# A change to a kernel

A Trainium2 kernel in Tile for eight cores. Each change is traced through the code before it is run; then its result is given, and at the end why.

## The inputs

From the reference program:

~~~python
D_MODEL = 1024
BATCH = 1
SEQ = 512
DEPTH = 1
LRU_HEADS = 8
LRU_BLOCK = D_MODEL // 8
D_LRU = LRU_HEADS * LRU_BLOCK
CONV_GROUPS = 4
D_CONV = CONV_GROUPS * (D_MODEL // 8)
D_MIX = D_LRU + D_CONV
D_IN = 2 * D_LRU + 3 * D_CONV
IN_SPLITS = (D_LRU, 2 * D_LRU, 2 * D_LRU + D_CONV, 2 * D_LRU + 2 * D_CONV)
LRU_CONV_W = 4
LRU_PADS = ((LRU_CONV_W - 1, 0), (0, LRU_CONV_W - 1))
LRU_C = 8.0
SHORT_CONV_W = 3
PEER_HEADS = 8
PEER_QDIM = 256
PEER_HALF = PEER_QDIM // 2
N_KEYS = 128
N_EXPERTS = N_KEYS * N_KEYS
PEER_TOPK = 16
PEER_CHUNK = 128
LN_EPS = 1e-5
RMS_EPS = 1e-6
ALPHA = (2.0 * DEPTH) ** 0.25
BETA = (8.0 * DEPTH) ** -0.25
kernel_name = "hymba_griffin_shortconv_peer_encoder_block"
_drawn_inputs = setup_float32
def setup_float32(seed: int = 0) -> dict:
    key = jax.random.key(0)
    ks = jax.random.split(key, 28)
    f32 = jnp.float32
    L = DEPTH
    def nrm(k, shape, scale):
        return jax.random.normal(k, shape, f32) * scale
    a0 = jax.random.uniform(ks[10], (L, 2, D_LRU), f32, minval=0.9, maxval=0.999)
    p = a0 ** (1.0 / LRU_C)
    lam = jnp.log(p) - jnp.log1p(-p)
    return {
        "x": nrm(ks[0], (BATCH, SEQ, D_MODEL), 1.0),
        "ln_emb_g": 1.0 + nrm(ks[1], (D_MODEL,), 0.02),
        "ln_emb_b": nrm(ks[2], (D_MODEL,), 0.02),
        "w_in": nrm(ks[3], (L, D_MODEL, D_IN), D_MODEL ** -0.5),
        "lru_conv_w": nrm(ks[4], (L, 2, LRU_CONV_W, D_LRU), LRU_CONV_W ** -0.5),
        "lru_conv_b": nrm(ks[5], (L, 2, D_LRU), 0.01),
        "lru_wa": nrm(ks[6], (L, 2, LRU_HEADS, LRU_BLOCK, LRU_BLOCK), LRU_BLOCK ** -0.5),
        "lru_ba": nrm(ks[7], (L, 2, D_LRU), 0.01),
        "lru_wx": nrm(ks[8], (L, 2, LRU_HEADS, LRU_BLOCK, LRU_BLOCK), LRU_BLOCK ** -0.5),
        "lru_bx": nrm(ks[9], (L, 2, D_LRU), 0.01),
        "lru_lambda": lam,
        "conv_w": nrm(ks[11], (L, SHORT_CONV_W, D_CONV), SHORT_CONV_W ** -0.5),
        "norm_lru_g": 1.0 + nrm(ks[12], (L, D_LRU), 0.02),
        "norm_conv_g": 1.0 + nrm(ks[13], (L, D_CONV), 0.02),
        "w_out": nrm(ks[14], (L, D_MIX, D_MODEL), BETA * D_MIX ** -0.5),
        "ln1_g": 1.0 + nrm(ks[15], (L, D_MODEL), 0.02),
        "ln1_b": nrm(ks[16], (L, D_MODEL), 0.02),
        "peer_wq": nrm(ks[17], (L, D_MODEL, PEER_HEADS * PEER_QDIM), D_MODEL ** -0.5),
        "peer_k1": nrm(ks[18], (L, N_KEYS, PEER_HALF), PEER_HALF ** -0.5),
        "peer_k2": nrm(ks[19], (L, N_KEYS, PEER_HALF), PEER_HALF ** -0.5),
        "peer_u": nrm(ks[20], (L, N_EXPERTS, D_MODEL), D_MODEL ** -0.5),
        "peer_v": nrm(ks[21], (L, N_EXPERTS, D_MODEL), BETA),
        "ln2_g": 1.0 + nrm(ks[22], (L, D_MODEL), 0.02),
        "ln2_b": nrm(ks[23], (L, D_MODEL), 0.02),
    }
def setup_float32(seed=0):
    import zlib
    import numpy as np
    out = dict(_drawn_inputs(seed))
    spreads = {}
    factors = {'lru_ba': 20.279, 'lru_bx': 6.741, 'norm_conv_g': 2.694, 'ln2_g': 7.967, 'ln2_b': 8.217}
    for name, (base, spread) in spreads.items():
        noise = np.random.default_rng([zlib.crc32(name.encode()), seed]).standard_normal(out[name].shape)
        drawn = base * np.exp(spread * noise) if base else spread * noise
        out[name] = __import__('jax').numpy.asarray(drawn.astype(out[name].dtype))
    for name, factor in factors.items():
        out[name] = (out[name] * factor).astype(out[name].dtype)
    return out
def setup_inputs():
    return {k: jnp.asarray(v).astype(jnp.bfloat16) for k, v in setup_float32(0).items()}
~~~

## The kernel

This version passes the check below. Parts that the changes do not touch are left out, as marked.

~~~python
from contextlib import ExitStack
import concourse.bass as bass
import concourse.tile as tile
from concourse import mybir
from concourse.masks import make_identity
AF = mybir.ActivationFunctionType
ALU = mybir.AluOpType
AX = mybir.AxisListType
F32 = mybir.dt.float32
BF = mybir.dt.bfloat16
I32 = mybir.dt.int32
U32 = mybir.dt.uint32
# ... lines 13 to 31 left out
def kernel(tc, ins, outs):
    nc = tc.nc
    out = outs[0]
    V, A, P, T = nc.vector, nc.scalar, nc.gpsimd, nc.tensor
    pid = nc.sync.partition_id()
    D = nc.sync.dma_start
    es = ExitStack()
    es.enter_context(tc.manual_schedule())
    P0 = es.enter_context(tc.sbuf_pool(name="p0", bufs=1))
    PS = es.enter_context(tc.psum_pool(name="ps", bufs=2))
    def mm(name):
        return PS.tile([128, 512], F32, name=name, tag="mm", bufs=4)
    def sm(name):
        return PS.tile([128, 512], F32, name=name, tag="sm", bufs=2)
    def tp(name, n=1024):
        return PS.tile([128, n], BF, name=name, tag="tp", bufs=2)
    identf = P0.tile([128, 128], F32, name="identf")
    identb = P0.tile([128, 128], BF, name="identb")
    onesf = P0.tile([128, 128], F32, name="onesf")
    onesb = P0.tile([128, 1], BF, name="onesb")
    mhalf = P0.tile([128, 8], F32, name="mhalf")
    sel64 = P0.tile([128, 64], BF, name="sel64")
    f64 = P0.tile([128, 64], F32, name="f64")
    f32_ = P0.tile([128, 32], F32, name="f32")
    f16 = P0.tile([128, 16], F32, name="f16")
    pair2 = P0.tile([128, 2, 64], F32, name="pair2")
    pair4 = P0.tile([128, 4, 32], F32, name="pair4")
    sel32 = P0.tile([128, 32], BF, name="sel32")
    iotaI = P0.tile([128, 128], I32, name="iotaI")
    iota16 = P0.tile([128, 16], BF, name="iota16")
    hmask = P0.tile([128, 2], BF, name="hmask")
    yr = P0.tile([128, 8, 64], BF, name="yr")
    ycr = P0.tile([64, 8, 64], BF, name="ycr")
    str_ = P0.tile([128, 8, 2], F32, name="str")
    H1T = P0.tile([128, 8, 8, 64], BF, name="H1T")
    UT = P0.tile([128, 16, 8, 128], BF, name="UT")
    h1 = P0.tile([128, 512], F32, name="h1")
    hT = P0.tile([128, 2, 8, 64], BF, name="hT")
    h1c = P0.tile([128, 4, 256], F32, name="h1c")
    g2 = P0.tile([128, 256], BF, name="g2")
    b2 = P0.tile([128, 256], BF, name="b2")
    kk = P0.tile([128, 2, 128], BF, name="kk")
    kT = P0.tile([128, 2, 128], BF, name="kT")
    rq = es.enter_context(tc.sbuf_pool(name="wqp", bufs=1, side="right"))
    wq = rq.tile([128, 8, 2048], BF, name="wq")
    wqf = wq[:].rearrange("p a c -> p (a c)")
    rs = ExitStack()
    W = rs.enter_context(tc.sbuf_pool(name="wp", bufs=1, side="right"))
    g1 = W.tile([128, 512], BF, name="g1")
    b1 = W.tile([128, 512], BF, name="b1")
    wol = W.tile([128, 8, 1024], BF, name="wol")
    woc = W.tile([64, 8, 1024], BF, name="woc")
    hres = W.tile([128, 512], F32, name="hres")
    e1 = ExitStack()
    E = e1.enter_context(tc.sbuf_pool(name="early", bufs=1))
    make_identity(nc, identf[:])
    V.tensor_copy(identb[:], identf[:])
    VG = E.tile([16, 128], BF, name="VG")
    VR = E.tile([21, 128], BF, name="VR")
    xt = E.tile([128, 4, 1024], BF, name="xt")
    win = E.tile([128, 8, 448], BF, name="win")
    wiv = ins["w_in"][0].rearrange("(a p) c -> p a c", p=128)
    def x_load(i):
        D(out=xt[:, i, :], in_=ins["x"][0, i * 128:(i + 1) * 128, :])
    D(out=VG[0:8, :], in_=ins["ln_emb_g"][:].rearrange("(r c) -> r c", r=8))
    D(out=VG[8:16, :], in_=ins["ln_emb_b"][:].rearrange("(r c) -> r c", r=8))
    x_load(0)
    x_load(1)
    D(out=win[:, :, 0:128], in_=wiv[:, :, bass.ds(pid * 128, 128)])
    x_load(2)
    x_load(3)
    V.memset(VR[:], 0.0)
    D(out=VR[0:8, :], in_=ins["lru_conv_w"][0].rearrange("d k c -> (d k) c"))
    for n, off in enumerate((2560, 3072)):
        D(out=win[:, :, 256 + n * 64:320 + n * 64], in_=wiv[:, :, bass.ds(pid * 64 + off, 64)])
    D(out=VR[8:10, :], in_=ins["lru_conv_b"][0])
    D(out=VR[10:12, :], in_=ins["lru_ba"][0])
    D(out=VR[12:14, :], in_=ins["lru_bx"][0])
    D(out=VR[14:16, :], in_=ins["lru_lambda"][0])
    D(out=VR[16:17, :], in_=ins["norm_lru_g"][:, :])
    D(out=VR[17:20, 0:64], in_=ins["conv_w"][0])
    D(out=VR[20:21, 0:64], in_=ins["norm_conv_g"][:, :])
    wa = E.tile([128, 2, 128], BF, name="wa")
    wx = E.tile([128, 2, 128], BF, name="wx")
    D(out=wa[:], in_=ins["lru_wa"][0].rearrange("d h i j -> i (d h) j"))
    D(out=wx[:], in_=ins["lru_wx"][0].rearrange("d h i j -> i (d h) j"))
    D(out=win[:, :, 128:256], in_=wiv[:, :, bass.ds(pid * 128 + 1024, 128)])
    D(out=win[:, :, 384:448], in_=wiv[:, :, bass.ds(pid * 64 + 2048, 64)])
# ... lines 120 to 126 stand in the diff
        D(out=un[j], in_=ins["peer_u"][0, j * 128:(j + 1) * 128, :])
    def u_tile(j, eng):
        ps = tp("ups")
        for dt in range(8):
            T.transpose(ps[:, dt * 128:(dt + 1) * 128], un[j][:, dt * 128:(dt + 1) * 128], identb[:])
        src = ps[:].rearrange("p (a b) -> p a b", a=8)
        if eng is A:
            A.copy(UT[:, j, :, :], src)
        else:
            V.tensor_copy(UT[:, j, :, :], src)
        if j % 2 and j < NW:
            q_load(j // 2, 0)
        if j == NW - 1:
            for dt in range(NW // 2, 8):
                q_load(dt, 0)
            for dt in range(8):
                q_load(dt, 1)
# ... lines 144 to 164 stand in the diff
        return t[:, dt, :].rearrange("p (g n c) -> p g n c", g=2, n=2)[:, :, n, :]
    def q_load(dt, n):
        D(out=q_cols(wq[:], dt, n), in_=q_cols(wqv, dt, n))
    V.memset(onesf[:], 1.0)
    V.memset(onesb[:], 1.0)
    V.memset(mhalf[:], -0.5)
    P.iota(iotaI[:], [[1, 128]], base=0, channel_multiplier=0)
    P.iota(iota16[:], [[1, 16]], base=0, channel_multiplier=0, allow_small_or_imprecise_dtypes=True)
    P.memset(h1c[:], 0.0)
    warm = P0.tile([128, 2], F32, name="warm")
    V.memset(warm[:], 1.0)
    A.activation(warm[:, 0:1], warm[:, 1:2], AF.Sqrt)
    V.tensor_tensor(f64[:], identf[:, 0:64], identf[:, 64:128], ALU.add)
    V.tensor_tensor(f32_[:], f64[:, 0:32], f64[:, 32:64], ALU.add)
    V.tensor_tensor(f16[:], f32_[:, 0:16], f32_[:, 16:32], ALU.add)
    V.tensor_copy(sel64[:], f64[:])
    V.memset(sel32[:], 0.0)
    V.tensor_copy(sel32[:, 0:16], f16[:])
    V.tensor_scalar(pair2[:], f64[:].unsqueeze(1).to_broadcast([128, 2, 64]), 0.5, None, ALU.mult)
    V.tensor_scalar(pair4[:], f32_[:].unsqueeze(1).to_broadcast([128, 4, 32]), 0.25, None, ALU.mult)
# ... lines 185 to 192 stand in the diff
    V.tensor_scalar(GB[:, :, 2], vps[:, 0:8], -1.0, None, ALU.mult)
    V.tensor_scalar(GB[:, :, 3], vps[:, 0:8], -1.0, None, ALU.mult)
    V.tensor_copy(GB[:, :, 4], vps[:, 8:16])
    V.tensor_copy(gb16[:], vps[:, 0:8])
    ones2 = E.tile([5, 128], BF, name="ones2")
    V.memset(ones2[:], 0.0)
    V.memset(ones2[0:2, :], 1.0)
    wg = E.tile([128, 8, 448], BF, name="wg")
    def wscale(c0, n):
        P.tensor_tensor(wg[:, :, c0:c0 + n], win[:, :, c0:c0 + n],
                        gb16[:].unsqueeze(2).to_broadcast([128, 8, n]), ALU.mult)
    wscale(0, 128)
    wscale(256, 128)
    mv = E.tile([128, 4, 2], F32, name="mv")
    xT = E.tile([128, 8, 512], BF, name="xT")
    for i in range(4):
        ps = tp("xps")
        for dt in range(8):
            T.transpose(ps[:, dt * 128:(dt + 1) * 128], xt[:, i, dt * 128:(dt + 1) * 128], identb[:])
        A.copy(xT[:, :, i * 128:(i + 1) * 128], ps[:].rearrange("p (a b) -> p a b", a=8))
        st = E.tile([128, 2, 6], F32, name="st", bufs=2)
# ... lines 214 to 219 stand in the diff
    A.activation(std[:], ve[:], AF.Sqrt)
    st5 = E.tile([128, 4, 5], BF, name="st5")
    V.tensor_copy(st5[:, :, 2], mv[:, :, 0])
    V.tensor_tensor(st5[:, :, 3], mv[:, :, 0], st5[:, :, 2], ALU.subtract)
    rstd = E.tile([128, 4], F32, name="rstd")
    V.reciprocal(rstd[:], std[:])
    V.tensor_copy(st5[:, :, 0], rstd[:])
    V.tensor_tensor(st5[:, :, 1], rstd[:], st5[:, :, 0], ALU.subtract)
    V.tensor_copy(st5[:, :, 4], std[:])
    CB = E.tile([5, 448], BF, name="CB")
    rowsb = E.tile([5, 512], BF, name="rowsb")
    Rb = E.tile([128, 512], F32, name="Rb")
    def cproj(c0, n):
        ps = sm("cps")
# ... lines 234 to 303 stand in the diff
    uu = th[:, 2:4, :]
    hh = a2
    pri = []
    for d in range(2):
        ps = mm("ri")
# ... lines 309 to 340 stand in the diff
    ys = E.tile([128, 8, 64], BF, name="ys")
    ysq = E.tile([128, 512], BF, name="ysq")
    V.tensor_tensor(yl[:], hh[:, 0, :], hh[:, 1, :], ALU.add)
    V.scalar_tensor_tensor(ys[:].rearrange("p a b -> p (a b)"), yl[:], col(16), gl[:], ALU.mult, ALU.mult)
    col1 = tc.collective(replica_groups=GROUPS, shared_outs=[yr[:], ycr[:], str_[:], H1T[:]], sems=4)
# ... lines 346 to 358 stand in the diff
        for j in range(8):
            T.matmul(o[:, 2 * j:2 * j + 1], ysq[:, j * 64:(j + 1) * 64], onesb[:], start=True, stop=True)
    for n in range(2):
        o = sps[n * 64:(n + 1) * 64, :]
        for j in range(8):
            T.matmul(o[:, 2 * j + 1:2 * j + 2], ycq[:, j * 64:(j + 1) * 64], onesb[0:64, :], start=True, stop=True)
    sts = E.tile([128, 8, 2], F32, name="sts")
    V.tensor_copy(sts[:], sps[:, 0:16].rearrange("p (a b) -> p a b", a=8))
    inc_s = cc.remote_dma_broadcast_einops(str_[:], sts[:], remote_sem=sst, rearrange="R p S f -> S p R f")
# ... lines 368 to 398 stand in the diff
    A.copy(kT[:], kps[:, 0:256].rearrange("p (a b) -> p a b", a=2))
    e1.close()
    L = es.enter_context(tc.sbuf_pool(name="late", bufs=1, reuse_waits="tile"))
    ACTT = L.tile([128, 16, 512], BF, name="ACTT")
# ... lines 403 to 410 stand in the diff
        for n in range(2):
            T.matmul(pc[n * 64:(n + 1) * 64, :], ycr[:, r, :], woc[:, r, n * 512:(n + 1) * 512], start=r == 0, stop=r == 7)
    for r in range(8):
        for n in range(2):
            T.matmul(pl[n * 64:(n + 1) * 64, :], yr[:, r, :], wol[:, r, n * 512:(n + 1) * 512], start=r == 0, stop=r == 7)
    st2 = W.tile([128, 2], F32, name="st2")
    V.tensor_reduce(st2[:], str_[:].rearrange("p r k -> p k r"), AX.X, ALU.add)
    V.tensor_scalar(st2[:, 0:1], st2[:, 0:1], 1.0 / 1024, 1e-6, ALU.mult, ALU.add)
    V.tensor_scalar(st2[:, 1:2], st2[:, 1:2], 1.0 / 512, 1e-6, ALU.mult, ALU.add)
# ... lines 420 to 434 stand in the diff
    V.scalar_tensor_tensor(hi[:], h1[:], rr, b1[:], ALU.mult, ALU.add)
    V.scalar_tensor_tensor(h1[:], h1[:], rr, b1[:], ALU.mult, ALU.add)
    V.tensor_tensor(lo[:], h1[:], hi[:], ALU.subtract)
    for w, src in enumerate((hi, lo)):
        ps = tp("hps")
        for k in range(4):
            T.transpose(ps[:, k * 128:(k + 1) * 128], src[:, k * 128:(k + 1) * 128], identb[:])
# ... lines 442 to 447 stand in the diff
    P.iota(iota[:], [[1, 128], [0, 16]], base=0, channel_multiplier=0, allow_small_or_imprecise_dtypes=True)
    for q in range(4):
        for ch in range(4):
            o = (q // 2) * 64 + ch * 16
            D(out=h1c[q * 32:q * 32 + 16, ch, :], in_=h1[o:o + 16, (q % 2) * 256:(q % 2) * 256 + 256])
    bcast(g2, ins["ln2_g"][0], 4)
    bcast(b2, ins["ln2_b"][0], 4)
    def v_load(q):
        A.dma_start(out=VV[:, q * 2:(q + 1) * 2, :],
                    in_=ins["peer_v"][0, q * 256:(q + 1) * 256, :].rearrange("(a p) d -> p a d", p=128))
    rs.close()
    M = es.enter_context(tc.sbuf_pool(name="mid", bufs=1, side="right", reuse_waits="tile"))
    Yr = M.tile([128, 4, 1024], BF, name="Yr")
    FIN = M.tile([128, 4, 8, 256], BF, name="FIN")
    qhi = M.tile([128, 1024], BF, name="qhi")
    qlo = M.tile([128, 1024], BF, name="qlo")
    S = M.tile([128, 8, 128], F32, name="S")
    vv = M.tile([128, 8, 16], F32, name="vv")
    ii = M.tile([128, 8, 16], I32, name="ii")
    i_f = M.tile([128, 8, 16], BF, name="i_f")
    cd = M.tile([128, 4, 112], F32, name="cd")
    tv = M.tile([128, 4, 16], F32, name="tv")
    def q_part(qp, b):
        h4, hf = b // 2, b % 2
# ... lines 472 to 479 stand in the diff
        s = slice(n * 512, (n + 1) * 512)
        A.copy(qhi[:, s], qp[:])
        V.tensor_tensor(qlo[:, s], qp[:], qhi[:, s], ALU.subtract)
    def scores(n):
        ps = mm("sc")
        for b in range(4):
            o = (n * 4 + b) * 128
            T.matmul(ps[:, b * 128:(b + 1) * 128], qhi[:, o:o + 128], kT[:, b % 2, :], start=True, stop=False)
            T.matmul(ps[:, b * 128:(b + 1) * 128], qlo[:, o:o + 128], kT[:, b % 2, :], start=False, stop=True)
        V.scalar_tensor_tensor(S[:, n * 4:(n + 1) * 4, :].bitcast(I32),
                               ps[:].rearrange("p (a b) -> p a b", a=4).bitcast(I32), -128,
                               iotaI[:].unsqueeze(1).to_broadcast([128, 4, 128]), ALU.bitwise_and, ALU.bitwise_or)
    def topk1(n):
        for b in range(n * 4, n * 4 + 4):
            V.max(vv[:, b, 0:8], S[:, b, :])
            V.match_replace(S[:, b, :], vv[:, b, 0:8], S[:, b, :], NEG)
            V.max(vv[:, b, 8:16], S[:, b, :])
    def topk2(n):
        hs = slice(n * 2, n * 2 + 2)
        v1, v2 = vv[:, n * 4:n * 4 + 4:2, :], vv[:, n * 4 + 1:n * 4 + 4:2, :]
        V.tensor_tensor(cd[:, hs, 0:64].rearrange("p h (a b) -> p h a b", a=4),
                        v1[:, :, 0:4].unsqueeze(3).to_broadcast([128, 2, 4, 16]),
                        v2.unsqueeze(2).to_broadcast([128, 2, 4, 16]), ALU.add)
        V.tensor_tensor(cd[:, hs, 64:112].rearrange("p h (a b) -> p h a b", a=12),
                        v1[:, :, 4:16].unsqueeze(3).to_broadcast([128, 2, 12, 4]),
                        v2[:, :, 0:4].unsqueeze(2).to_broadcast([128, 2, 12, 4]), ALU.add)
        V.scalar_tensor_tensor(cd[:, hs, :].bitcast(I32), cd[:, hs, :].bitcast(I32), -128,
                               iotaI[:, 0:112].unsqueeze(1).to_broadcast([128, 2, 112]),
                               ALU.bitwise_and, ALU.bitwise_or)
        for h in range(n * 2, n * 2 + 2):
            V.max(tv[:, h, 0:8], cd[:, h, :])
            V.match_replace(cd[:, h, :], tv[:, h, 0:8], cd[:, h, :], NEG)
            V.max(tv[:, h, 8:16], cd[:, h, :])
    qp = [mm("q0"), mm("q1")]
    for b in range(4):
        q_part(qp[0], b)
    q_split(qp[0], 0)
    q_part(qp[1], 4)
    q_part(qp[1], 5)
    scores(0)
    topk1(0)
    q_part(qp[1], 6)
    q_part(qp[1], 7)
    q_split(qp[1], 1)
    col2 = tc.collective(replica_groups=GROUPS, shared_outs=[Gr[:], Yr[:], FIN[:]], sems=12)
    cc = col2.__enter__()
    sems = cc.sems
    def act(j, parts=()):
        ps = mm("ac")
        for dt in range(8):
            T.matmul(ps[:].rearrange("p (r t) -> p r t", r=8), UT[:, j, dt, :], H1T[:, :, dt, :],
                     start=dt == 0, stop=dt == 7)
            if dt % 4 == 3 and len(parts) > dt // 4:
                parts[dt // 4]()
        A.activation(ACTT[:, j, :], ps[:], AF.Gelu)
    A.activation(warm[:, 0:1], warm[:, 1:2], AF.Gelu)
    act(0)
    for q in range(8):
        v_load(q)
    scores(1)
# ... lines 540 to 547 stand in the diff
    ex = M.tile([128, 4, 16], F32, name="ex")
    V.tensor_tensor(ex[:], tv[:], tv[:, :, 0:1].to_broadcast([128, 4, 16]), ALU.subtract)
    A.activation(ex[:], ex[:], AF.Exp)
    pos_ = M.tile([128, 64], I32, name="pos")
    pos = pos_[:]
    V.tensor_scalar(pos, tv[:].rearrange("p h k -> p (h k)").bitcast(I32), 127, None, ALU.bitwise_and)
    s4 = M.tile([128, 64], I32, name="s4")
    s2_ = M.tile([128, 64], I32, name="s2")
    am = M.tile([128, 64], BF, name="am")
    bm = M.tile([128, 64], I32, name="bm")
    bmf = M.tile([128, 64], BF, name="bmf")
    V.tensor_scalar(s4[:], pos, 4, None, ALU.arith_shift_right)
    V.tensor_scalar(s2_[:], pos, 2, None, ALU.arith_shift_right)
    V.scalar_tensor_tensor(am[:], s2_[:], -12.0, s4[:], ALU.add, ALU.max)
    V.tensor_scalar(bm[:], pos, 64.0, 12.0, ALU.is_lt, ALU.mult)
    V.scalar_tensor_tensor(bm[:], bm[:], 3, pos, ALU.bitwise_or, ALU.bitwise_and)
    V.tensor_copy(bmf[:], bm[:])
    for w, (src, off) in enumerate(((am, 0), (bmf, 1))):
        eq = S[:].rearrange("p b k -> p (b k)").bitcast(BF)[:, w * 1024:w * 1024 + 1024].rearrange(
            "p (h k a) -> p h k a", h=4, k=16)
        V.tensor_tensor(eq, src[:].rearrange("p (h k) -> p h k", h=4).unsqueeze(3).to_broadcast([128, 4, 16, 16]),
                        iota16[:].unsqueeze(1).unsqueeze(1).to_broadcast([128, 4, 16, 16]), ALU.is_equal)
        V.tensor_tensor(eq, eq, i_f[:, off::2, :].unsqueeze(2).to_broadcast([128, 4, 16, 16]), ALU.mult)
        with nc.allow_low_precision(reason="sum with a single nonzero term, an integer below 128"):
            V.tensor_reduce(val[:, w, :].rearrange("p (h k) -> p h k", h=4), eq, AX.X, ALU.add)
    zz = M.tile([128, 4], F32, name="zz")
    V.tensor_reduce(zz[:], ex[:], AX.X, ALU.add)
    V.reciprocal(zz[:], zz[:])
    V.tensor_tensor(val[:, 2, :].rearrange("p (h k) -> p h k", h=4), ex[:],
                    zz[:].unsqueeze(2).to_broadcast([128, 4, 16]), ALU.mult)
# ... lines 578 to 585 stand in the diff
    ID = M.tile([128, 3, 64], BF, name="ID")
    V.tensor_copy(ID[:], ips[:, 0:192].rearrange("p (a b) -> p a b", a=3))
    def wqv_(o):
        return wqf[:, o * 2048:(o + 1) * 2048]
    onehot = {}
    def hot(ch):
        o1 = wqv_(ch % 2).rearrange("p (i t) -> p i t", t=16)
        o2 = wqv_(2 + ch % 2).rearrange("p (i t) -> p i t", t=16)
        ts = slice(ch * 16, (ch + 1) * 16)
        def bc(q):
            return ID[:, q, ts].unsqueeze(1).to_broadcast([128, 128, 16])
        V.tensor_tensor(o1, iota[:], bc(0), ALU.is_equal)
        V.tensor_tensor(o2, iota[:], bc(1), ALU.is_equal)
        V.tensor_tensor(o1, o1, bc(2), ALU.mult)
        onehot[ch] = (o1, o2)
    def gate_part(ch, t4):
        def run():
            o1, o2 = onehot[ch]
            gs = wqv_(4 + ch % 2).rearrange("p (c i t) -> p c i t", c=8, i=16)
            ps = sm("gp")
            for t in range(4):
                tt = t4 * 4 + t
                T.matmul(ps[:, t * 128:(t + 1) * 128], o2[:, :, tt], o1[:, :, tt], start=True, stop=True)
            A.copy(gs[:, :, :, t4 * 4:t4 * 4 + 4].rearrange("p c i t -> p t (c i)"),
                   ps[:].rearrange("p (t c) -> p t c", t=4))
        return run
    def gsend(ch):
        gs = wqv_(4 + ch % 2).rearrange("p (c f) -> p c f", c=8)
        return cc.remote_dma_broadcast_einops(Gr[:, ch, :, :], gs, remote_sem=sems[ch], rearrange="R p S f -> S p R f")
    def gwait(ch, inc):
        cc.wait_inc(sems[ch], inc, acquire=[Gr[:, ch, :, :]])
    gas = {}
    def gact(ch, half):
        if half == 0:
            gas[ch] = wqv_(6 + ch % 2).rearrange("p (j r t) -> p j r t", j=16, r=8)
        js = slice(half * 8, half * 8 + 8)
        V.tensor_tensor(gas[ch][:, js], Gr[:, ch, :, :].rearrange("p r (j t) -> p j r t", j=16)[:, js],
# ... lines 623 to 649 stand in the diff
        for j in range(j0, j1):
            for n in range(2):
# ... lines 652 to 661 stand in the diff
        pf = sm("pf")
        for q in range(4):
            T.matmul(pf[q * 32:(q + 1) * 32, 0:256], sel32[:], Yr[:, ch, q * 256:(q + 1) * 256], start=True, stop=True)
        x2 = M.tile([128, 256], F32, name="x2", bufs=2)
        V.scalar_tensor_tensor(x2[:], h1c[:, ch, :], ALPHA, pf[:, 0:256], ALU.mult, ALU.add)
        x2t[ch] = (x2, ln_moments(M, x2[:], f"l2{ch}"))
    def ln2b(ch):
        x2, m = x2t[ch]
        mu, rr = ln_finish(M, m, pair4, f"l2{ch}")
        V.scalar_tensor_tensor(x2[:], x2[:], mu, g2[:], ALU.subtract, ALU.mult)
        fo = M.tile([128, 256], BF, name="fo", bufs=2)
        V.scalar_tensor_tensor(fo[:], x2[:], rr, b2[:], ALU.mult, ALU.add)
        fin_inc[ch] = cc.remote_dma_broadcast_einops(FIN[:, ch, :, :], fo[:], remote_sem=sems[8 + ch],
                                                     repeat="R p f -> S p R f")
    ov = out[0].rearrange("(r c t) (q d) -> c q t r d", r=8, c=4, q=4)
    def store(ch):
        cc.wait_inc(sems[8 + ch], fin_inc[ch], acquire=[FIN[:, ch, :, :]])
        for q in range(4):
# ... lines 680 to 696 stand in the diff
    cc.wait_inc(sems[7], yinc, acquire=[Yr[:, 3, :]])
    ln2a(3)
    ln2b(3)
    store(3)
    col2.__exit__(None, None, None)
    es.close()
~~~

## The check

Each version is built for the chip and then run in the instruction-level simulator with its race detector on. The run must end, and the outputs must be finite and agree with the reference within bounds. A version can fail by a data race, a semaphore race, a deadlock, NaN or inf, wrong values, a read of memory that it has not written, or a refusal by the build. The simulator fills memory that was never written with NaN and refuses most reads of bytes that still belong to an earlier tile. Tile gives a tile its slot at its first write; tiles of one tag take their slots in the order in which the code first writes them, while other ready work may be reordered; a deadlock over slots is found when the kernel is built.

## Change 1, to the kernel above

~~~diff
--- before.py
+++ after.py
@@ -120,7 +120,7 @@
     def bcast(t, ap, q):
         n = 1024 // q
         D(out=t[:], in_=ap.rearrange("(q c) -> q c", q=q).unsqueeze(1).to_broadcast([q, 128 // q, n]))
-    NW = 13
+    NW = 12
     un = [wqf[:, j * 1024:(j + 1) * 1024] for j in range(NW)]
     un += [P0.tile([128, 1024], BF, name=f"un{b}")[:] for b in range(16 - NW)]
     def u_load(j):
@@ -144,21 +144,21 @@
     xo = E.tile([128, 512], BF, name="xo")
     g0 = E.tile([128, 512], BF, name="g0")
     b0 = E.tile([128, 512], BF, name="b0")
-    for j in range(6):
-        u_load(j)
+    for n in range(2):
+        D(out=xo[n * 64:(n + 1) * 64, :], in_=ins["x"][0, bass.ds(pid * 64, 64), n * 512:(n + 1) * 512])
     D(out=kk[:, 0, :], in_=ins["peer_k1"][0])
     D(out=kk[:, 1, :], in_=ins["peer_k2"][0])
-    D(out=woc[:], in_=ins["w_out"][0, 1024:1536, :].rearrange("(r p) d -> p r d", p=64))
-    for n in range(2):
-        D(out=xo[n * 64:(n + 1) * 64, :], in_=ins["x"][0, bass.ds(pid * 64, 64), n * 512:(n + 1) * 512])
     bcast(g0, ins["ln_emb_g"][:], 2)
     bcast(b0, ins["ln_emb_b"][:], 2)
+    bcast(g1, ins["ln1_g"][0], 2)
+    bcast(b1, ins["ln1_b"][0], 2)
+    for j in range(5):
+        u_load(j)
+    D(out=woc[:], in_=ins["w_out"][0, 1024:1536, :].rearrange("(r p) d -> p r d", p=64))
     for n in range(2):
         D(out=wol[:, n * 4:(n + 1) * 4, :],
           in_=ins["w_out"][0, n * 512:(n + 1) * 512, :].rearrange("(r p) d -> p r d", p=128))
-    bcast(g1, ins["ln1_g"][0], 2)
-    bcast(b1, ins["ln1_b"][0], 2)
-    for j in range(6, 16):
+    for j in range(5, 16):
         u_load(j)
     wqv = ins["peer_wq"][0].rearrange("(a p) c -> p a c", p=128)
     def q_cols(t, dt, n):
@@ -185,8 +185,35 @@
     V.memset(hmask[:], 0.0)
     V.memset(hmask[0:64, 0:1], 1.0)
     V.memset(hmask[64:128, 1:2], 1.0)
+    def ln_moments(pool, src, name):
+        st = pool.tile([128, 6], F32, name=name + "s")
+        V.bn_stats(st[:], src)
+        m = pool.tile([128, 2], F32, name=name + "m")
+        V.bn_aggr(m[:], st[:])
+        V.scalar_tensor_tensor(m[:, 1:2], m[:, 0:1], m[:, 0:1], m[:, 1:2], ALU.mult, ALU.add)
+        return m
+    def ln_finish(pool, m, pair, name):
+        ps = sm(name + "p")
+        T.matmul(ps[:, 0:2], pair[:].rearrange("p a b -> p (a b)"), m[:], start=True, stop=True)
+        r = pool.tile([128, 4], F32, name=name + "r")
+        V.tensor_copy(r[:, 0:2], ps[:, 0:2])
+        V.scalar_tensor_tensor(r[:, 2:3], r[:, 0:1], r[:, 0:1], r[:, 1:2], ALU.mult, ALU.subtract)
+        V.tensor_scalar(r[:, 2:3], r[:, 2:3], -1.0, 1e-5, ALU.mult, ALU.add)
+        A.activation(r[:, 2:3], r[:, 2:3], AF.Sqrt)
+        V.reciprocal(r[:, 3:4], r[:, 2:3])
+        return r[:, 0:1], r[:, 3:4]
+    def ln_stats(pool, src, pair, name):
+        return ln_finish(pool, ln_moments(pool, src, name), pair, name)
+    zt = P0.tile([128, 512], BF, name="zt")
+    V.memset(zt[:], 0.0)
+    def busy(n):
+        ps = sm("busy")
+        for _ in range(n):
+            T.matmul(ps[:], identb[:], zt[:], start=True, stop=True)
+    busy(3)
     vps = tp("vps")
     T.transpose(vps[:, 0:16], VG[:], identb[0:16, 0:16])
+    busy(2)
     GB = E.tile([128, 8, 5], BF, name="GB")
     gb16 = E.tile([128, 8], BF, name="gb16")
     V.memset(GB[:], 0.0)
@@ -214,6 +241,8 @@
         for s in range(2):
             V.bn_stats(st[:, s, :], xt[:, i, s * 512:(s + 1) * 512])
         V.bn_aggr(mv[:, i, :], st[:])
+        if i == 1:
+            busy(6)
     ve = E.tile([128, 4], F32, name="ve")
     V.tensor_scalar(ve[:], mv[:, :, 1], 1e-5, None, ALU.add)
     std = E.tile([128, 4], F32, name="std")
@@ -234,70 +263,73 @@
         for dt in range(8):
             T.matmul(ps[0:5, 0:n], GB[:, dt, :], win[:, dt, c0:c0 + n], start=dt == 0, stop=dt == 7)
         A.copy(CB[:, c0:c0 + n], ps[0:5, 0:n])
-    def zbegin(c0, n, name):
+    def zmore(ps, c0, n, d0, d1=8):
+        for dt in range(d0, d1):
+            T.matmul(ps[0:n, :], wg[:, dt, c0:c0 + n], xT[:, dt, :], start=dt == 0, stop=False)
+    def zbegin(c0, n, name, d1=8):
         ps = mm(name)
-        for dt in range(8):
-            T.matmul(ps[0:n, :], wg[:, dt, c0:c0 + n], xT[:, dt, :], start=dt == 0, stop=False)
+        zmore(ps, c0, n, 0, d1)
         return ps
     def zend(ps, c0, n):
         T.matmul(ps[0:n, :], CB[:, c0:c0 + n], rowsb[:], start=False, stop=True)
         return ps
+    def col(i, n=128):
+        return VC[0:n, i:i + 1]
     cproj(0, 128)
+    vps2 = tp("vps2")
+    T.transpose(vps2[:, 0:21], VR[:], identb[0:21, 0:21])
     rps = tp("rps")
+    busy(3)
     for i in range(4):
         T.transpose(rps[0:5, i * 128:(i + 1) * 128], st5[:, i, :], identb[:])
     V.tensor_copy(rowsb[:], rps[0:5, 0:512])
-    zx = zbegin(0, 128, "zx")
+    zx = zbegin(0, 128, "zx", 4)
     Rps = mm("Rps")
     T.matmul(Rps[:], ones2[:], rowsb[:], start=True, stop=True)
+    zmore(zx, 0, 128, 4)
     zend(zx, 0, 128)
-    A.copy(Rb[:], Rps[:])
-    vps2 = tp("vps2")
-    T.transpose(vps2[:, 0:21], VR[:], identb[0:21, 0:21])
+    cproj(128, 320)
     VC = E.tile([128, 21], F32, name="VC")
     V.tensor_copy(VC[:], vps2[:, 0:21])
-    def col(i, n=128):
-        return VC[0:n, i:i + 1]
     hb = E.tile([128, 4], F32, name="hb")
     V.tensor_scalar(hb[:], VC[:, 10:14], 0.5, None, ALU.mult)
     dw = E.tile([128, 8, 128], BF, name="dw")
-    for k in range(8):
-        V.tensor_scalar(dw[:, k, :], identb[:], col(k), None, ALU.mult)
     spl = E.tile([128, 2], F32, name="spl")
     A.activation(spl[:], VC[:, 14:16], AF.Softplus, scale=-1.0)
     c4 = E.tile([128, 2], F32, name="c4")
+    A.copy(Rb[:], Rps[:])
+    A.activation(warm[:, 0:1], warm[:, 1:2], AF.Exp)
+    for k in range(8):
+        V.tensor_scalar(dw[:, k, :], identb[:], col(k), None, ALU.mult)
     xrp = E.tile([128, 518], BF, name="xrp")
     P.memset(xrp[:, 0:3], 0.0)
     P.memset(xrp[:, 515:518], 0.0)
     V.tensor_tensor(xrp[:, 3:515], zx[:], Rb[:], ALU.mult)
     V.tensor_scalar(c4[:], spl[:], -4.0, None, ALU.mult)
-    cproj(128, 320)
-    zcx = zend(zbegin(256, 128, "zcx"), 256, 128)
+    zcx = zbegin(256, 128, "zcx", 4)
     R2 = E.tile([64, 512], F32, name="R2")
     P.tensor_tensor(R2[:], Rb[0:64, :], Rb[0:64, :], ALU.mult)
     wscale(128, 128)
     wscale(384, 64)
-    A.activation(warm[:, 0:1], warm[:, 1:2], AF.Exp)
     scr = win[:].rearrange("p a b -> p (a b)").bitcast(F32)
     zcc = scr[0:64, 0:512]
     pp = scr[0:64, 512:1026]
     cvt = scr[0:64, 1030:1542]
+    P.memset(pp[:, 0:1], 0.0)
+    P.memset(pp[:, 513:514], 0.0)
+    m0 = ln_moments(E, xo[:], "l0")
     xc = E.tile([128, 2, 512], BF, name="xc")
+    pcv = []
     for d in range(2):
         ps = mm("cv")
         for k in range(4):
             o = k + 3 * d
             T.matmul(ps[:], dw[:, d * 4 + k, :], xrp[:, o:o + 512], start=k == 0, stop=k == 3)
-        if d == 0:
-            A.activation(xc[:, d, :], ps[:], AF.Identity, bias=col(8 + d))
-        else:
-            V.tensor_scalar(xc[:, d, :], ps[:], col(8 + d), None, ALU.add)
-    P.memset(pp[:, 0:1], 0.0)
-    P.memset(pp[:, 513:514], 0.0)
-    V.tensor_tensor(zcc, zcx[0:64, :], R2[:], ALU.mult)
-    V.tensor_tensor(pp[:, 1:513], zcx[64:128, :], zcc, ALU.mult)
-    V.tensor_scalar(cvt, pp[:, 0:512], col(17, 64), None, ALU.mult)
-    V.scalar_tensor_tensor(cvt, pp[:, 1:513], col(18, 64), cvt, ALU.mult, ALU.add)
+        pcv.append(ps)
+    A.activation(xc[:, 0, :], pcv[0][:], AF.Identity, bias=col(8))
+    V.tensor_scalar(xc[:, 1, :], pcv[1][:], col(9), None, ALU.add)
+    zmore(zcx, 256, 128, 4)
+    zend(zcx, 256, 128)
     th = xt[:].rearrange("p a b -> p (a b)").bitcast(F32).rearrange("p (k t) -> p k t", k=4)
     aa = E.tile([128, 2, 512], F32, name="aa")
     a2 = E.tile([128, 2, 512], F32, name="a2")
@@ -309,32 +341,39 @@
         T.matmul(ps[:], wa[:, d, :], xc[:, d, :], start=True, stop=True)
         A.activation(th[:, d, :], ps[:], AF.Tanh, scale=0.5, bias=hb[:, d:d + 1])
         A.activation(aa[:, d, :], th[:, d, :], AF.Exp, scale=c4[:, d:d + 1], bias=c4[:, d:d + 1])
+        if d == 0:
+            V.tensor_tensor(zcc, zcx[0:64, :], R2[:], ALU.mult)
+            V.tensor_tensor(pp[:, 1:513], zcx[64:128, :], zcc, ALU.mult)
+        V.scalar_tensor_tensor(a2[:, d, :], aa[:, d, :], -0.25, aa[:, d, :], ALU.mult, ALU.mult)
+        V.tensor_scalar(a2[:, d, :], a2[:, d, :], 0.25, 1e-30, ALU.add, ALU.max)
         ps = mm("ri")
         T.matmul(ps[:], wx[:, d, :], xc[:, d, :], start=True, stop=True)
         pri.append(ps)
     for d in range(2):
         A.activation(th[:, 2 + d, :], pri[d][:], AF.Tanh, scale=0.5, bias=hb[:, 2 + d:3 + d])
-    for d in range(2):
-        V.scalar_tensor_tensor(a2[:, d, :], aa[:, d, :], -0.25, aa[:, d, :], ALU.mult, ALU.mult)
-        V.tensor_scalar(a2[:, d, :], a2[:, d, :], 0.25, 1e-30, ALU.add, ALU.max)
+    cv2 = E.tile([64, 512], F32, name="cv2")
+    P.tensor_scalar(cvt, pp[:, 0:512], col(17, 64), None, ALU.mult)
+    for k in (1, 2):
+        P.tensor_scalar(cv2[:], pp[:, k:k + 512], col(17 + k, 64), None, ALU.mult)
+        P.tensor_tensor(cvt, cvt, cv2[:], ALU.add)
     for d in range(2):
         A.activation(a2[:, d, :], a2[:, d, :], AF.Sqrt)
+    mu0, rr0 = ln_finish(E, m0, pair2, "l0")
     zg_ = zend(zbegin(128, 128, "zg"), 128, 128)
     zcb = zend(zbegin(384, 64, "zcb"), 384, 64)
-    V.scalar_tensor_tensor(cvt, pp[:, 2:514], col(19, 64), cvt, ALU.mult, ALU.add)
+    zg = E.tile([128, 512], F32, name="zg")
     V.scalar_tensor_tensor(uu[:, 0, :], th[:, 2, :], 1.0, xc[:, 0, :], ALU.add, ALU.mult)
     V.scalar_tensor_tensor(uu[:, 1, :], th[:, 3, :], 1.0, xc[:, 1, :], ALU.add, ALU.mult)
-    zg = E.tile([128, 512], F32, name="zg")
+    V.tensor_tensor(uu[:, 0, :], uu[:, 0, :], a2[:, 0, :], ALU.mult)
+    V.tensor_tensor_scan(hh[:, 0, :], aa[:, 0, :], uu[:, 0, :], 0.0, ALU.mult, ALU.add)
     V.tensor_tensor(zg[:], zg_[:], Rb[:], ALU.mult)
     gl = zg
     A.activation(gl[:], zg[:], AF.Gelu_apprx_tanh)
+    V.tensor_tensor(uu[:, 1, :], uu[:, 1, :], a2[:, 1, :], ALU.mult)
+    V.tensor_tensor_scan(hh[:, 1, ::-1], aa[:, 1, ::-1], uu[:, 1, ::-1], 0.0, ALU.mult, ALU.add)
     u_tile(0, A)
     u_tile(1, A)
     u_tile(2, A)
-    V.tensor_tensor(uu[:, 0, :], uu[:, 0, :], a2[:, 0, :], ALU.mult)
-    V.tensor_tensor_scan(hh[:, 0, :], aa[:, 0, :], uu[:, 0, :], 0.0, ALU.mult, ALU.add)
-    V.tensor_tensor(uu[:, 1, :], uu[:, 1, :], a2[:, 1, :], ALU.mult)
-    V.tensor_tensor_scan(hh[:, 1, ::-1], aa[:, 1, ::-1], uu[:, 1, ::-1], 0.0, ALU.mult, ALU.add)
     ycs = E.tile([64, 8, 64], BF, name="ycs")
     ycq = E.tile([64, 512], BF, name="ycq")
     yl = E.tile([128, 512], F32, name="yl")
@@ -346,13 +385,14 @@
     cc = col1.__enter__()
     sy, sc_, sst, sh = cc.sems
     inc_y = cc.remote_dma_broadcast_einops(yr[:], ys[:], remote_sem=sy, rearrange="R p S f -> S p R f")
+    V.tensor_tensor(zcc, zcb[0:64, :], Rb[0:64, :], ALU.mult)
     V.tensor_tensor(yl[:], yl[:], gl[:], ALU.mult)
     A.activation(ysq[:], yl[:], AF.Square)
-    V.tensor_tensor(zcc, zcb[0:64, :], Rb[0:64, :], ALU.mult)
     V.scalar_tensor_tensor(ycs[:].rearrange("p a b -> p (a b)"), cvt, col(20, 64), zcc, ALU.mult, ALU.mult)
     inc_c = cc.remote_dma_broadcast_einops(ycr[:], ycs[:], remote_sem=sc_, rearrange="R p S f -> S p R f")
     V.tensor_tensor(cvt, cvt, zcc, ALU.mult)
     A.activation(ycq[:], cvt, AF.Square)
+    A.activation(warm[:, 0:1], warm[:, 1:2], AF.Sqrt)
     sps = sm("sps")
     for n in range(2):
         o = sps[n * 64:(n + 1) * 64, :]
@@ -368,31 +408,12 @@
     cc.wait_inc(sy, inc_y, acquire=[yr[:]])
     cc.wait_inc(sc_, inc_c, acquire=[ycr[:]])
     cc.wait_inc(sst, inc_s, acquire=[str_[:]])
-    def ln_moments(pool, src, name):
-        st = pool.tile([128, 6], F32, name=name + "s")
-        V.bn_stats(st[:], src)
-        m = pool.tile([128, 2], F32, name=name + "m")
-        V.bn_aggr(m[:], st[:])
-        V.scalar_tensor_tensor(m[:, 1:2], m[:, 0:1], m[:, 0:1], m[:, 1:2], ALU.mult, ALU.add)
-        return m
-    def ln_finish(pool, m, pair, name):
-        ps = sm(name + "p")
-        T.matmul(ps[:, 0:2], pair[:].rearrange("p a b -> p (a b)"), m[:], start=True, stop=True)
-        r = pool.tile([128, 4], F32, name=name + "r")
-        V.tensor_copy(r[:, 0:2], ps[:, 0:2])
-        V.scalar_tensor_tensor(r[:, 2:3], r[:, 0:1], r[:, 0:1], r[:, 1:2], ALU.mult, ALU.subtract)
-        V.tensor_scalar(r[:, 2:3], r[:, 2:3], -1.0, 1e-5, ALU.mult, ALU.add)
-        A.activation(r[:, 2:3], r[:, 2:3], AF.Sqrt)
-        V.reciprocal(r[:, 3:4], r[:, 2:3])
-        return r[:, 0:1], r[:, 3:4]
-    def ln_stats(pool, src, pair, name):
-        return ln_finish(pool, ln_moments(pool, src, name), pair, name)
     u_tile(3, A)
-    u_tile(4, A)
-    mu, rr = ln_stats(E, xo[:], pair2, "l0")
-    V.scalar_tensor_tensor(hres[:], xo[:], mu, g0[:], ALU.subtract, ALU.mult)
-    V.scalar_tensor_tensor(hres[:], hres[:], rr, b0[:], ALU.mult, ALU.add)
+    u_tile(4, V)
+    V.scalar_tensor_tensor(hres[:], xo[:], mu0, g0[:], ALU.subtract, ALU.mult)
+    V.scalar_tensor_tensor(hres[:], hres[:], rr0, b0[:], ALU.mult, ALU.add)
     V.tensor_scalar(hres[:], hres[:], ALPHA, None, ALU.mult)
+    u_tile(5, A)
     kps = tp("kps")
     for i in range(2):
         T.transpose(kps[:, i * 128:(i + 1) * 128], kk[:, i, :], identb[:])
@@ -403,8 +424,8 @@
     Gr = L.tile([128, 4, 8, 256], BF, name="Gr")
     VV = L.tile([128, 16, 1024], BF, name="VV")
     iota = L.tile([128, 128, 16], BF, name="iota")
-    for j in range(5, 10):
-        u_tile(j, V if j % 3 == 2 else A)
+    u_tile(6, V)
+    u_tile(7, A)
     pl = mm("pl")
     pc = mm("pc")
     for r in range(8):
@@ -420,15 +441,17 @@
     rms = W.tile([128, 2], F32, name="rms")
     A.activation(st2[:], st2[:], AF.Sqrt)
     V.reciprocal(rms[:], st2[:])
-    for j in range(10, 13):
-        u_tile(j, A)
     pre = W.tile([128, 512], F32, name="pre")
     V.scalar_tensor_tensor(pre[:], pc[:], rms[:, 1:2], hres[:], ALU.mult, ALU.add)
     V.scalar_tensor_tensor(pre[:], pl[:], rms[:, 0:1], pre[:], ALU.mult, ALU.add)
+    u_tile(8, A)
+    u_tile(9, A)
+    u_tile(10, A)
     mu, rr = ln_stats(W, pre[:], pair2, "l1")
+    u_tile(11, A)
+    u_tile(12, A)
     u_tile(13, A)
-    u_tile(14, A)
-    u_tile(15, A)
+    busy(2)
     V.scalar_tensor_tensor(h1[:], pre[:], mu, g1[:], ALU.subtract, ALU.mult)
     hi = W.tile([128, 512], BF, name="hi")
     lo = W.tile([128, 512], BF, name="lo")
@@ -442,6 +465,7 @@
         A.copy(hT[:, w, :, :].rearrange("p (n k) t -> p k n t", n=2),
                ps[:, 0:512].rearrange("p (k n t) -> p k n t", k=4, n=2))
         if w == 0:
+            busy(4)
             inc = cc.remote_dma_broadcast_einops(H1T[:], hT[:, 0, :, :], remote_sem=sh, repeat="R p a b -> S p R a b")
     cc.wait_inc(sh, inc, acquire=[H1T[:]])
     col1.__exit__(None, None, None)
@@ -472,8 +496,8 @@
         for hg in range(2):
             o = ((b % 4) * 2 + hg) * 64
             c = (hg * 4 + h4) * 256 + hf * 128
-            for dt in range(8):
-                for w in range(2):
+            for w in range(2):
+                for dt in range(8):
                     T.matmul(qp[:, o:o + 64], wq[:, dt, c:c + 128], hT[:, w, dt, :],
                              start=dt == 0 and w == 0, stop=dt == 7 and w == 1)
     def q_split(qp, n):
@@ -540,8 +564,10 @@
     topk2(0)
     topk1(1)
     topk2(1)
+    u_tile(14, A)
     for j in range(1, 6):
         act(j)
+    u_tile(15, A)
     V.tensor_scalar(ii[:], vv[:].bitcast(I32), 127, None, ALU.bitwise_and)
     V.tensor_copy(i_f[:], ii[:])
     val = M.tile([128, 3, 64], BF, name="val")
@@ -578,8 +604,8 @@
     pad = M.tile([128, 3, 2, 64], BF, name="pad")
     V.tensor_tensor(pad[:], val[:].unsqueeze(2).to_broadcast([128, 3, 2, 64]),
                     hmask[:].unsqueeze(1).unsqueeze(3).to_broadcast([128, 3, 2, 64]), ALU.mult)
-    act(6)
-    act(7)
+    for j in range(6, 10):
+        act(j)
     ips = sm("ips")
     for q in range(3):
         T.matmul(ips[:, q * 64:(q + 1) * 64], pad[:, q, :, :].rearrange("p a b -> p (a b)"), sel64[:], start=True, stop=True)
@@ -623,27 +649,20 @@
                         ACTT[:].rearrange("p j (r t) -> p j r t", r=8)[:, js, :, ch * 16:(ch + 1) * 16], ALU.mult)
     hot(0)
     hot(1)
-    act(8, [gate_part(0, 0), gate_part(0, 1)])
-    act(9, [gate_part(0, 2), gate_part(0, 3)])
+    act(10)
+    act(11)
+    act(12, [gate_part(0, 0), gate_part(0, 1)])
+    act(13, [gate_part(0, 2), gate_part(0, 3)])
     gi = [gsend(0)]
     hot(2)
-    act(10, [gate_part(1, 0), gate_part(1, 1)])
-    act(11, [gate_part(1, 2), gate_part(1, 3)])
+    act(14, [gate_part(1, 0), gate_part(1, 1)])
+    act(15, [gate_part(1, 2), gate_part(1, 3)])
     gi.append(gsend(1))
     gwait(0, gi[0])
     hot(3)
     gact(0, 0)
-    act(12, [gate_part(2, 0), gate_part(2, 1)])
-    act(13, [gate_part(2, 2), gate_part(2, 3)])
-    gi.append(gsend(2))
-    gwait(1, gi[1])
-    act(14, [gate_part(3, 0), gate_part(3, 1)])
-    act(15, [gate_part(3, 2), gate_part(3, 3)])
-    gi.append(gsend(3))
-    gwait(2, gi[2])
+    gact(0, 1)
     A.activation(warm[:, 0:1], warm[:, 1:2], AF.Sqrt)
-    gact(0, 1)
-    gwait(3, gi[3])
     fin_inc = {}
     def vpart(ch, py, j0, j1):
         ga = gas[ch]
@@ -652,10 +671,10 @@
                 T.matmul(py[n][:], ga[:, j, :, :].rearrange("p r t -> p (r t)"), VV[:, j, n * 512:(n + 1) * 512],
                          start=j == 0, stop=j == 15)
     def vsend(ch, py):
-        yo = M.tile([128, 1024], BF, name="yo", bufs=2)
+        yo = wqv_(ch % 2)[:, 0:1024]
         A.copy(yo[:, 0:512], py[0][:])
         V.tensor_copy(yo[:, 512:1024], py[1][:])
-        return cc.remote_dma_broadcast_einops(Yr[:, ch, :], yo[:], remote_sem=sems[4 + ch],
+        return cc.remote_dma_broadcast_einops(Yr[:, ch, :], yo, remote_sem=sems[4 + ch],
                                               rearrange="R (S p) f -> S (R p) f")
     x2t = {}
     def ln2a(ch):
@@ -680,17 +699,28 @@
             D(out=ov[ch, q], in_=FIN[q * 32:q * 32 + 16, ch, :, :])
     for ch in range(4):
         py = [mm("y0"), mm("y1")]
-        vpart(ch, py, 0, 5)
+        if ch == 0:
+            for k in range(2):
+                for t4 in range(4):
+                    vpart(ch, py, k * 4 + t4, k * 4 + t4 + 1)
+                    gate_part(2 + k, t4)()
+                gi.append(gsend(2 + k))
+                gwait(1 + k, gi[1 + k])
+            vpart(ch, py, 8, 10)
+        else:
+            vpart(ch, py, 0, 5)
         if ch > 0:
             cc.wait_inc(sems[3 + ch], yinc, acquire=[Yr[:, ch - 1, :]])
             ln2a(ch - 1)
-        vpart(ch, py, 5, 10)
         if ch > 0:
+            vpart(ch, py, 5, 10)
             ln2b(ch - 1)
         if ch < 3:
             gact(ch + 1, 0)
             gact(ch + 1, 1)
         vpart(ch, py, 10, 16)
+        if ch == 0:
+            gwait(3, gi[3])
         yinc = vsend(ch, py)
         if ch > 0:
             store(ch - 1)
~~~

### Trace

1. Hunks in order.
 - `NW` 13→12: `un` gains a fourth 2048-byte P0 tile; the `q_load` triggers in `u_tile` shift.
 - Loads reordered: `xo`, `kk`, `g0`, `b0`, `g1`, `b1` before `u_load`s; `u_load` still covers 0..4 and 5..15.
 - `ln_*` helpers move up; new `zt` (1024 bytes, P0) and `busy(n)` on tag "sm".
 - `busy(6)` inside the `xps` loop.
 - `zmore` splits projections; `vps2`, `cproj(128, 320)`, `Rb` copy and pads move; `zcx` stays open across the conv matmuls.
 - `zcc`, `pp`, `a2` enter the `ri` loop; the short conv moves to GpSimd with `cv2`; `ln_finish(E, m0, ...)` and scans move.
 - `zcc` from `zcb` moves; Sqrt warm-up added.
 - `u_tile`s redistributed, 14 and 15 after topk; `busy(2)`, `busy(4)`.
 - `q_part` loop nest swapped.
 - acts come before most gates; gates 2 and 3 interleave with chunk 0's `vpart`; `yo` moves into `wq`.

2. `NW = 12`. `un[j]` for j<12 is `wqf[:, j*1024:(j+1)*1024]`, so `wq` row dt holds `un[2dt]` and `un[2dt+1]`. Does a `q_load` overwrite an untransposed tile? j=1 triggers `q_load(0, 0)` after tiles 0 and 1. j=11 triggers `q_load(5, 0)`, then `range(6, 8)` gives rows 6 and 7, then all eight with n=1. Rows 6 and 7 hold no `un` now, and tiles 0..11 are transposed in order before this point. Tiles 12..15 sit in P0 as `un0`..`un3`. All 16 half-rows are loaded before `q_part`. Closed by `if j == NW - 1:`.

3. Space. P0 in bytes: the constants through `hmask` 3526, `yr`+`ycr`+`str` 2112, `H1T` 8192, `UT` 32768, `h1`+`hT`+`h1c` 8192, `g2`+`b2`+`kk`+`kT` 2048, `un` 8192, `zt` 1024, `warm` 8: about 66062. `wq` is 32768.
 - Late with `mid`: L is 16384+16384+32768+4096 = 69632; M without `yo` is about 42700. Total about 211160 against about 208 KiB. Before, P0 was 3072 smaller but `yo` took 2×2048, so this peak falls by 1024 from a version that builds.
 - Late with `wp`: W is about 41000 (`wol`, `woc` 16384 each, `hres`, `pre` 2048 each, four 1024s), total about 209450, below the old peak of about 212190.
 - Early: E is about 65800 including `cv2` 2048; total about 205600. All three fit.

4. "sm" has two slots. First writes: busy 0, busy 1, busy(6) 0, cps 1, busy(3) 0, cps 1, `l0p` 0, `sps` 1, `l1p` 0, busy(2) 1, busy(4) 0, `ips` 1. Is an older tile read after its slot's next owner is first written? `A.copy(CB...)` ends each cps inside `cproj`; `V.tensor_copy(r[:, 0:2], ps[:, 0:2])` ends `l0p` and `l1p`; `sts` copies `sps` before `busy(2)`. The busy tiles have only matmuls, each with `start=True`, reading `identb` and the `zt` set by `V.memset(zt[:], 0.0)`. Their bank is theirs alone, so no open group loses its bits. No cycle.

5. "tp" has two slots: vps 0, xps 1,0,1,0, vps2 1, rps 0, then ups. vps is fully read into `GB` and `gb16` before xps 1. vps2 is now written before rps and read by `V.tensor_copy(VC[:], vps2[:, 0:21])` before any ups. Every other tp tile is emptied right after it is filled, tiles 14 and 15 included.

6. "mm" has four slots: zx 0, Rps 1, zcx 2, cv 3, cv 1, ri 0, then likely 3, 1, 0, zg 2, zcb 1, pl 3, pc 0. The danger is zcx, open longer, and both `pcv` tiles. cv d=1 takes slot 1 after `A.copy(Rb[:], Rps[:])`. The first wa takes slot 0 after `xrp` has read zx. The d=0 wx matmul takes a cv slot, emptied by an `xc` write; zcx is read by `V.tensor_tensor(zcc, zcx[0:64, :], ...)` and the `pp` product, both written under `if d == 0:` before that `mm("ri")`, and its slot 2 goes to a later tile. The other cv slot, emptied by an `xc` write too, likely goes to the d=1 wa. The d=1 wx, zg and zcb follow Tanh reads on ScalarE or the two zcx reads. All releases lie earlier in program order.

7. Accumulation. `zbegin(0, 128, "zx", 4)` starts only at dt=0; Rps comes in another bank; `zmore(zx, 0, 128, 4)` adds dt 4..7 with `start=False`; `zend` stops. zcx is alike, its weights from `wscale(256, 128)` much earlier. The Trainium skill says a first matmul clears its whole bank of bits, and no other group enters these banks.

8. `scr` aliases `win`. Does an early `P.memset(pp[:, 0:1], 0.0)` destroy weights still needed? `cproj(128, 320)` and both remaining `wscale` calls now precede it; later projections read `wg`. `CB[:, 128:448]` exists before the ends of zcx, zg and zcb. No live `win` read remains.

9. GpSimd conv: `cvt = pp[0:512]*w0`, then k=1 and 2 multiply `pp[:, k:k + 512]` by `col(17 + k, 64)` into `cv2` and add. The last slice ends at 514, the width of `pp`. Operands are fp32 SBUF on partitions 0..63, never PSUM, which GpSimd may not touch. The same 16-partition groups are read and written each time, so the skill's warning about different Q7 cores does not bite; Tile orders VectorE's `pp` write before and `ycs` after. The sum equals the old one.

10. `a2` in the loop reads `aa[:, d, :]` just after its Exp. `hh` aliases `a2`: each `uu*a2` product precedes the scan that overwrites that half, and direction 1 is untouched by direction 0. `m0` needs `xo`, loaded earlier; `mu0` and `rr0` are read in `hres` before `e1.close()`. `zcc` from `zcb` comes after `pp` was formed and before `ycs`. Values stand.

11. `q_part`: with w outer, the first matmul is (w=0, dt=0) and the last (w=1, dt=7), matching `start` and `stop`.

12. Gates. `hot(0)` and `hot(1)` fill `wqv_` blocks 0..3 after every query matmul. Chunks 0 and 1 gate in acts 12..15. `hot(2)` overwrites blocks 0 and 2 after `gate_part(0, 3)`; `hot(3)` overwrites 1 and 3 after `gate_part(1, 3)`. `gact(0, 1)` reads `ACTT` tiles 8..15, all issued. UT 14 and 15 are written before `act(14)`.

13. Chunk 0: j runs 0..7 interleaved with gates 2 and 3, then 8..10, then 10..16, so each j appears once. In k=0, gates 2 refill block 4 after `gsend(0)`, a tracked read of `wq`; `gi[2]` is appended, then `gwait(1, gi[1])`. In k=1 block 5 is refilled, `gi[3]` appended, `gwait(2, gi[2])`. `gact(1, ...)` has Gr[1]. `gwait(3, gi[3])` precedes `gact(3, ...)` in ch=2. Every core sends before its matching wait, so no crossed wait appears. "y0"/"y1" own two mm banks; gates use "sm".

14. `yo = wqv_(ch % 2)[:, 0:1024]`. Is block 0 or 1 still an operand? `o1` of chunks 2 and 3 lives there, and `gate_part(2, 3)` and `gate_part(3, 3)` are issued in chunk 0 before `vsend(0)`. For ch=2 block 0 is rewritten after chunk 0's broadcast read it; that read and the write both name `wq` bytes, so Tile orders them. The gas blocks are 6 and 7. The shape stays [128, 1024].

15. Weighing: no fault was found. The riskiest new access is `yo` over the one-hot blocks, closed by `gate_part(2 + k, t4)()` preceding `vsend(0)`; next is zcx's slot 2, closed by the `if d == 0:` reads. The tracking of broadcast reads rests on Tile. The forecast is that the version passes.

Verdict before the run: it passes the check (chance of passing: 85 in 100).

### Result

The version passed the check.

## Why change 1 passed

A near version read memory that it had not written, or went out of bounds:

~~~text
concourse.bass_interp.WorkerFailure: Worker process crashed during simulation: 1 (exit code 1), 2 (exit code 1), 3 (exit code 1), 4 (exit code 1), 5 (exit code 1), 6 (exit code 1), 7 (exit code 1), 8 (exit code 1)
Worker 1 raised RuntimeError: Attempt to read data for sbuf tensor rowsb_335 (id: 69) accessed memory that's uninitialized
(The other workers' errors are in this exception's `raised`, and on stderr.)
~~~

From that version to this one:

~~~diff
--- before.py
+++ after.py
@@ -283,4 +283,5 @@
     for i in range(4):
         T.transpose(rps[0:5, i * 128:(i + 1) * 128], st5[:, i, :], identb[:])
+    V.tensor_copy(rowsb[:], rps[0:5, 0:512])
     zx = zbegin(0, 128, "zx", 4)
     Rps = mm("Rps")
@@ -290,5 +291,4 @@
     cproj(128, 320)
     VC = E.tile([128, 21], F32, name="VC")
-    V.tensor_copy(rowsb[:], rps[0:5, 0:512])
     V.tensor_copy(VC[:], vps2[:, 0:21])
     hb = E.tile([128, 4], F32, name="hb")
~~~

The place where the reshuffled projection code could most easily have broken is the producer of `rowsb`. Change 1 splits the zx projection and puts `Rps` inside it. `T.matmul(Rps[:], ones2[:], rowsb[:], start=True, stop=True)` reads all five rows of `rowsb`, and `zend(zx, 0, 128)` reads them again. The only printed write is `V.tensor_copy(rowsb[:], rps[0:5, 0:512])`. In this version it stands directly after the four `T.transpose(rps[0:5, ...)` calls and before `zx = zbegin(0, 128, "zx", 4)`, so both reads follow it in the code.

The near version has the same copy after `cproj(128, 320)` and `VC = E.tile(...)`, hence after both readers. Tile takes dependencies from the order in which the code writes accesses: a read written ahead of the only write gets no edge from that write. Its message names `rowsb_335` as "uninitialized", which fits; the reader is likely the `Rps` matmul, since the message gives no instruction. The rule comes from the code together with the message.

The other risk, zcx held open across the convolution, is closed by its two reads under `if d == 0:`, written before any tile that takes that bank again.

The trace in hindsight. The forecast was right. Step 6 with step 7 carried the projection reshuffle, yet neither traced who writes `rowsb`, the fault of the near version; the pass was reached without closing that risk. Step 6 is false in "pl 3, pc 0": a tile gets its slot at its first write, and the matmuls into `pc` are written before those into `pl`, so `pc` takes slot 3 and `pl` slot 0. The slip is harmless, because the Tanh reads had already emptied both slots. Step 4's slots stand when recounted by first writes. Step 13's "8..10, then 10..16" stands when read as half-open ranges, which cover 8, 9 and 10 to 15. The result settles for the build that the pools of step 3 fit, and in the simulator step 15's doubt about `yo` over the one-hot blocks; a chip was not run.

To carry over. When a projection is split and its matmuls are moved, check for each operand tile, here `rowsb`, that its write still stands in the code before the first matmul that reads it.
